# A change to a kernel

A Trainium2 kernel in raw Bass. Each change is traced through the code before it is run; then its result is given, and at the end why.

## The inputs

From the reference program:

~~~python
D_MODEL = 1024
BATCH = 1
SEQ = 256
DEPTH = 1
HEAD_DIM = 64
NSA_HEADS = 8
NSA_GROUPS = 2
NSA_REP = NSA_HEADS // NSA_GROUPS
CMP_BLOCK = 32
CMP_STRIDE = 16
CMP_HIDDEN = 256
SEL_BLOCK = 64
SEL_TOPK = 16
NSA_WINDOW = 512
NSA_QBLOCK = 128
SWA_HEADS = 8
SWA_KV_HEADS = 2
SWA_REP = SWA_HEADS // SWA_KV_HEADS
SWA_WINDOW = 128
SWA_QBLOCK = 128
D_FF = 4 * D_MODEL
NUM_BUCKETS = 32
MAX_DISTANCE = 1024
N_BIAS_HEADS = NSA_HEADS + SWA_HEADS
RMS_EPS = 1e-6
NSA_Q_DIM = NSA_HEADS * HEAD_DIM
NSA_KV_DIM = NSA_GROUPS * HEAD_DIM
SWA_Q_DIM = SWA_HEADS * HEAD_DIM
SWA_KV_DIM = SWA_KV_HEADS * HEAD_DIM
IN_SIZES = (NSA_Q_DIM,) + (NSA_KV_DIM,) * 6 + (3 * NSA_HEADS, SWA_Q_DIM, SWA_KV_DIM, SWA_KV_DIM, D_MODEL, D_MODEL)
IN_DIM = int(sum(IN_SIZES))
IN_OFFSETS = tuple(int(o) for o in np.cumsum(IN_SIZES)[:-1])
EPS = 1e-6
POOL_WINDOWS = (2, 4, 8, 16)
POOL_GROUPS = 4
POOL_WIDTH = D_MODEL // 2
POOL_GROUP_DIM = POOL_WIDTH // POOL_GROUPS
DN_HEADS = 8
CONV_WIDTH = 4
def setup_inputs(seed=0):
    out = dict(first_inputs(seed))
    for name, value in second_inputs(seed + 1).items():
        if name != "x":
            out[name + "_2"] = value
    return out
def setup_inputs(seed=0):
    import zlib
    import numpy as np
    out = dict(_drawn_inputs(seed))
    spreads = {}
    factors = {'attn_sinks': 6.288, 'dn_norm_w_2': 4.043, 'ffn_norm_w_2': 2.957}
    for name, (base, spread) in spreads.items():
        noise = np.random.default_rng([zlib.crc32(name.encode()), seed]).standard_normal(out[name].shape)
        drawn = base * np.exp(spread * noise) if base else spread * noise
        out[name] = jnp.asarray(drawn.astype(out[name].dtype))
    for name, factor in factors.items():
        out[name] = (out[name] * factor).astype(out[name].dtype)
    return out
~~~

## The kernel

This version passes the check below. Parts that the changes do not touch are left out, as marked.

~~~python
import concourse.bass as bass
from concourse import mybir
from contextlib import ExitStack
T = 256
D = 1024
EPS = 1e-6
UNITS = 465
KSL, KWN, QN0, KC, VC, TM, KSW, GA5, GB = 0, 1, 2, 6, 7, 8, 12, 30, 33
UPA, UPB, WO, MLP = 41, 45, 49, 57
XA, PGA, CK, CQVZ, PGA2, PU, PGB, DU, MX = 121, 125, 130, 138, 162, 165, 169, 177, 185
QU, DN, UP = 193, 209, 337
W1_AT = {15 + 2 * n: ("kv"[n // 4], n % 4) for n in range(8)}
# ... lines 13 to 21 left out
while _u < UP + 125:
    SLOTS.append((_u, _u + 1) if _u in PAIRS else (_u,))
    _u = SLOTS[-1][-1] + 1
SLOTS.append((UP + 125, UP + 126, UP + 127))
SLOT_OF = {u: s for s, units in enumerate(SLOTS) for u in units}
MLP_UNITS = [x for q in range(9) for x in (
    [("in", 4 * q + i) for i in range(4)] if q < 8 else []) + ([("out", q - 1, i) for i in range(4)] if q > 0 else [])]
HID = {x[1]: MLP + n for n, x in enumerate(MLP_UNITS) if x[0] == "in"}
OUT = {x[1:]: MLP + n for n, x in enumerate(MLP_UNITS) if x[0] == "out"}
CHAN = {CK + n: u for n, u in enumerate(
    [8 + h for h in range(8)] + [u for h in range(8) for u in (h, 16 + h, 24 + h)])}
# ... lines 33 to 38 stand in the diff
    if UPA + 6 <= u < UPA + 10:
        return 256
    if u == XA + 2:
# ... lines 42 to 46 left out
    if QU + 2 <= u < DN + 2:
        return 320
    return 384 if DN + 2 <= u < DN + 50 else 0
def bank_of(u):
# ... lines 51 to 75 left out
    def __init__(self, handle, steps, by=1):
        self.handle, self.by = handle, by
        self.order = list(steps)
        self.value = {s: by * (n + 1) for n, s in enumerate(self.order)}
        assert len(self.value) == len(self.order)
        self.told = 0
    def sent(self, step):
        assert self.order[self.told] == step, (step, self.order[self.told])
        self.told += 1
        return self.handle, self.by
    def at(self, step):
        return self.handle, self.value[step]
# ... lines 88 to 91 left out
    def until(self, unit, tick=0):
        while self.t < 4 * SLOT_OF[unit] + tick:
            yield
# ... lines 95 to 99 left out
def flat(x):
    return x.rearrange("p a b -> p (a b)")
# ... lines 102 to 105 left out
def half(tile):
    return slice(128 * tile, 128 * tile + 128)
def program(nc, I, out):
# ... lines 109 to 114 left out
    with ExitStack() as ctx:
        sb = lambda name, shape, dt: ctx.enter_context(nc.sbuf_tensor(name, shape, dt))
        steps = lambda name, order, by=1: Steps(ctx.enter_context(nc.semaphore(name)), order, by)
        big = sb("big", [128, 32768], F32)
        XW = sb("xw", [128, 8, 2 * T], F32R)
        GW = sb("gw", [128, 8, 2 * T], F32R)
        XH, XL, GH, GL = XW[:, :, 0:T], XW[:, :, T:2 * T], GW[:, :, 0:T], GW[:, :, T:2 * T]
        RR, RW = 4, 3
        raw = sb("raw", [128, RR, 1024], F32)
        WH = sb("wh", [128, RW, 1024], F32R)
        WL = sb("wl", [128, RW, 1024], F32R)
# ... lines 126 to 128 left out
        ET = misc[:, 0:512].rearrange("p (n t) -> p n t", n=2)
        GATE = misc[:, 512:768]
        IOTA = misc[:, 768:896]
        RS2 = misc[:, 896:900]
# ... lines 133 to 138 stand in the diff
        n = 0
        for name, w in (("mix_pre", 8), ("mix_post", 8), ("mlp_pre", 8), ("mlp_post", 8), ("mix2", 8), ("ffn", 8),
# ... lines 141 to 158 left out
        TMP = A.take(1024, T)
# ... lines 160 to 193 left out
        S = [A.take(512, T) for i in range(6)]
# ... lines 195 to 201 left out
        HRS = Z[:, 328:330]
# ... lines 203 to 205 left out
        HT = [TMP[:, i, :] for i in range(3)]
# ... lines 207 to 250 left out
        U1, U2K, UPOS, UJ = (SMALL[:, 256 * (7 + i):256 * (8 + i)].bitcast(U32).rearrange("p (t h k) -> p t h k", t=2,
                                                                                         k=16) for i in range(4))
# ... lines 253 to 259 stand in the diff
        halves = [(0, 0), (0, 1), (1, 0), (1, 1)]
        load = [steps(f"load{i}", range(i, UNITS, RR), 16) for i in range(RR)]
        early = [steps(f"early{i}", [i], 16) for i in range(2)]
        hi = steps("hi", halves + list(range(2, UNITS)))
        lo = steps("lo", halves + list(range(2, UNITS)))
        lop = steps("lo_pool", [u for u in range(UNITS) if lo_share(u)])
        unit = steps("unit", range(UP + 125))
# ... lines 267 to 278 stand in the diff
        for u in range(UP):
            if TM <= u < KSW or u in W1_AT or (MLP <= u < XA and MLP_UNITS[u - MLP][0] == "out"):
                continue
            bank_before[u] = _last.get(bank_of(u))
            _last[bank_of(u)] = u
# ... lines 284 to 351 left out
        rqD = steps("relu_sq", range(32))
# ... lines 353 to 434 left out
        tkD = steps("topk", [x for h in range(8) for x in [(h, tile, y) for tile in range(2) for y in TOP] + [
            (h, "uj"), (h, "upos")] + ([(h - 1, "red", k) for k in range(2)] if h else []) + [(h, "eq", k) for k in range(2)]]
            + ["max", "sub", (7, "red", 0), (7, "red", 1), "sum", "recip", "gate"])
        tkG = steps("topk_pool", [(h, x) for h in range(8) for x in ("pos", "f1", "j", "f2", "mul0", "mul1")])
        tkP = steps("topk_pe", ["ids", "gate"])
# ... lines 440 to 447 stand in the diff
        dnG = steps("down_pool", range(BUILD - DN, 128))
        puA = steps("part_hi", range(128))
        puD = steps("part_lo", range(128))
        oP = steps("out_pe", [(tile, k) for tile in range(2) for k in range(2)])
        fnA = steps("final_act", [(tile, x) for tile in range(2) for x in ("sq0", "sq1", "scale")])
        fnD = steps("final_dve", [(tile, x) for tile in range(2) for x in ("a", "g", "b", "scale")])
# ... lines 454 to 478 left out
        def due(first):
            return min(first + (2 if first == MLP + 63 else 3), UNITS)
        with nc.Block() as block:
# ... lines 482 to 575 left out
                        e.wait_ge(*(fnD if k else fnA).at((tile, "scale")))
# ... lines 577 to 580 left out
            def _(e):
                clock = Clock()
                def mm(o, a, b, first=True, last=True):
                    return e.matmul(o, a, b, start=first, stop=last, skip_group_check=True)
# ... lines 585 to 588 left out
                def lo_ready(u):
                    e.wait_ge(*lo.at(u))
                    if lo_share(u):
                        e.wait_ge(*lop.at(u))
# ... lines 593 to 607 left out
                def low_ready(u, k):
# ... lines 609 to 620 left out
                    elif MLP <= u < XA and MLP_UNITS[u - MLP][0] == "out" and MLP_UNITS[u - MLP][2] == 0:
                        e.wait_ge(*hD.at(4 * MLP_UNITS[u - MLP][1] + k))
                def bank_ready(u):
                    if bank_before.get(u) is not None:
                        e.wait_ge(*evacuated(bank_before[u]))
                    if u == QS_AT[0]:
                        e.wait_ge(*tmA.at((1, "gate")))
                    if u == OUT[0, 3]:
                        e.wait_ge(*stA.at(2))
                    if u == QU + 3:
                        e.wait_ge(*ogD.at(3))
                    if u == DN + 6:
                        e.wait_ge(*scA.at(6))
                def products(u, o, xh, xl, k0=0, first=True, last=True):
                    wh, wl = WH[:, u % RW, :], WL[:, u % RW, :]
                    nk = 8 if o.shape[-1] == T else 4
                    n = 0
                    for g in range(8 // nk):
                        t = o[:, T * g:T * g + T]
                        for k in range(nk):
                            c = half(k * 8 // nk + g)
                            if n == 0:
                                if first:
                                    bank_ready(u)
                                e.wait_ge(*hi.at(u))
                            if g == 0:
                                high_ready(u, k)
                            mm(t, wh[:, c], xh[:, k0 + k, :], first and n == 0, False)
                            if g == 0:
                                low_ready(u, k)
                            mm(t, wh[:, c], xl[:, k0 + k, :], False, False)
                            if n == 0:
                                lo_ready(u)
                            z = mm(t, wl[:, c], xh[:, k0 + k, :], False, last and k == nk - 1)
                            n += 1
                            if n == 8:
# ... lines 657 to 662 stand in the diff
                        for u in units:
                            o = banks[bank_of(u)][:, 0:T]
                            wh, wl = WH[:, u % RW, c], WL[:, u % RW, c]
                            if k == 0:
                                bank_ready(u)
                            if u < 2 and k % 4 == 0:
                                e.wait_ge(*hi.at((u, k // 4)))
                            elif k == 0:
                                e.wait_ge(*hi.at(u))
                            high_ready(u, k)
                            mm(o, wh, xh[:, k, :], k == 0, False)
# ... lines 674 to 680 left out
                            if k == 7:
                                z.then_inc(*unit.sent(u))
                        if k % 2:
                            yield
                def compress(u):
# ... lines 686 to 692 left out
                    e.wait_ge(*hi.at(u))
# ... lines 694 to 724 left out
                def expert_up(u):
# ... lines 726 to 729 left out
                    for tile in range(2):
# ... lines 731 to 742 left out
                        if tile == 1:
                            z.then_inc(*unit.sent(u))
                        yield
                        yield
                def last_expert_up():
                    for tile, k, n in [(0, 0, 125), (0, 1, 125), (0, 0, 126), (0, 1, 126), (0, 0, 127), (0, 1, 127)] + [
# ... lines 749 to 752 left out
                        if tile == 0 and k == 0:
                            e.wait_ge(*hi.at(u))
# ... lines 755 to 763 left out
                def stage(units):
# ... lines 765 to 770 left out
                        return products_and_compress(units)
                    if TM <= u < KSW:
# ... lines 773 to 778 stand in the diff
                    if PU <= u < PGB:
                        return products(u, b[:, :], XH, XL)
                    if MLP <= u < XA and MLP_UNITS[u - MLP][0] == "out":
                        q = MLP_UNITS[u - MLP][1]
                        return products(u, b[:, :], GH, GL, 4 * (q % 2), q == 0, q == 7)
                    if CK <= u < DU or MX <= u < QU or DN <= u:
# ... lines 785 to 882 left out
                def values(s):
                    tile, kind, c, g, heads, n, run = geometry(s)
                    nb = tile + 1
                    v = 128 * kind + 64 * g
                    if c == 0:
                        e.wait_ge(*(afD.at((run - 1, "scale")) if run else biD.at(0)))
                    if s == 0:
                        e.wait_ge(*tmA.at((1, "gate")))
                    e.wait_ge(*atC.at(s))
                    for m, h in enumerate(heads):
                        for j in range(nb):
                            z = columns(banks[6][:, 64 * h:64 * h + 64], PTS[s % 4][:, half(m * nb + j)],
                                        V[:, j, v:v + 64], j == 0, j == nb - 1)
                    z.then_inc(*atV.sent(s))
# ... lines 897 to 1041 left out
                def delta_side():
                    for x in QUADS:
                        yield from clock.until(CK + AT[x] // 4, AT[x] % 4)
                        four(x)
# ... lines 1046 to 1067 left out
                def topk_side():
                    b = banks[7]
                    yield from clock.until(QU + 61, 0)
                    e.wait_ge(*tkD.at((7, "red", 1)))
                    e.wait_ge(*scA.at(7))
                    for tile in range(2):
                        for n, src in enumerate((FP, FJ)):
                            z = e.transpose(b[:, 256 * n + 128 * tile:256 * n + 128 * tile + 128],
                                            src[:, tile, :, :].rearrange("p h k -> p (h k)"), ident[:, :])
                    z.then_inc(*tkP.sent("ids"))
                    yield from clock.until(QU + 61, 3)
                    e.wait_ge(*tkD.at("gate"))
                    e.wait_ge(*tkA.at("ids"))
                    for tile in range(2):
                        z = e.transpose(b[:, half(tile)], TS[:, tile, :, :].rearrange("p h k -> p (h k)"), ident[:, :])
                    z.then_inc(*tkP.sent("gate"))
                def build_side():
                    for g in range(NB):
                        yield from clock.until(BUILD + g, 0)
                        b = banks[(2, 7)[g % 2]]
                        if g == 0:
# ... lines 1089 to 1097 stand in the diff
                    u = units[0]
                    if u in (MLP, XA):
                        turn(1 if u == MLP else 3)
# ... lines 1101 to 1112 left out
            def _(e):
                clock = Clock()
                at = {"split": 0, "evac": 0, "after": 0}
                def act(o, x, f, **kw):
                    return e.activation(o, x, f, **kw)
                def split(end):
                    while at["split"] < end:
                        u = at["split"]
                        at["split"] += 1
                        if u < 2:
                            for k in range(2):
                                w = slice(512 * k, 512 * k + 512)
                                e.wait_ge(*(load[u] if k else early[u]).at(u))
                                act(WH[:, u, w], raw[:, u, w], AF.Copy).then_inc(*hi.sent((u, k)))
                        else:
                            e.wait_ge(*load[u % RR].at(u))
                            if u >= RW:
                                e.wait_ge(*unit.at(u - RW))
                            act(WH[:, u % RW, :], raw[:, u % RR, :], AF.Copy).then_inc(*hi.sent(u))
                def unscaled(n, c, gain):
                    act(XH[:, c, :], H[:, c, :], AF.Copy, scale=gain[:, c:c + 1]).then_inc(*xhi.sent((n, c)))
# ... lines 1134 to 1137 left out
                def spread(n):
                    e.wait_ge(*stP.at((n, "spread")))
                    act(RSB, banks[BANK_STAT[n]][:, T:2 * T], AF.Copy).then_inc(*stA.sent(n))
# ... lines 1141 to 1148 left out
                def evac(u):
                    b = banks[bank_of(u)]
                    ps = b[:, 0:T]
                    if u == KSW - 1:
                        e.wait_ge(*unit.at(u))
                        e.wait_ge(*hrD.at(0))
                        for tile in range(2):
                            b = banks[(2, 0)[tile]]
                            act(V[:, tile, :], b[:, 0:384], AF.Copy,
                                scale=RS2[:, 2 + tile:3 + tile]).then_inc(*tmA.sent((tile, "v")))
                            act(GT[:, tile, :], b[:, 384:408], AF.Tanh,
                                scale=HRS[:, tile:tile + 1]).then_inc(*tmA.sent((tile, "gate")))
                    elif WO <= u < MLP:
                        c = u - WO
                        e.wait_ge(*unit.at(u))
                        square(1, c, ps)
                        act(Y[:, c, :], ps, AF.Copy).then_inc(*evA.sent(u))
                    elif MLP <= u < XA and MLP_UNITS[u - MLP][0] == "in":
                        n = MLP_UNITS[u - MLP][1]
# ... lines 1168 to 1174 stand in the diff
                        for k in range(2):
                            square(3, 2 * i + k, b[:, T * k:T * k + T])
                    elif u in CHAN and CHAN[u] < 24:
                        x = CHAN[u]
                        n = CONV_AT[x]
                        e.wait_ge(*unit.at(u))
                        if n >= 3:
                            e.wait_ge(*siA.at(CONV[n - 3]))
                        act(CT[n % 3], ps, AF.Copy, scale=COL["conv"][:, 4 * x + 3:4 * x + 4]).then_inc(*cvA.sent(x))
                    elif u in CHAN:
                        e.wait_ge(*unit.at(u))
                        act(SZ[:, CHAN[u] - 24, :], ps, AF.Silu).then_inc(*evA.sent(u))
                    elif PGA2 <= u < PU:
                        e.wait_ge(*unit.at(u))
                        act(GA2[:, 5 + u - PGA2, :], ps, AF.Tanh, scale=0.5).then_inc(*evA.sent(u))
                    elif PGB <= u < DU:
                        e.wait_ge(*unit.at(u))
                        act(GB2[:, u - PGB, :], ps, AF.Tanh, scale=0.5).then_inc(*evA.sent(u))
# ... lines 1193 to 1199 stand in the diff
                            e.wait_ge(*evD.at(QU + 15))
                        if m < T:
                            z = act(ACTS[:, n, m:T], ps[:, m:T], AF.Gelu)
                        if m > 0:
                            if n > BUILD - DN:
# ... lines 1205 to 1210 stand in the diff
                        e.wait_ge(*evD.at(u))
                        act(x, x, AF.Tanh, scale=0.5).then_inc(*thA.sent(u))
                    elif UPB <= u < WO:
# ... lines 1214 to 1216 left out
                        act(XH[:, k, :], SA[:, k, :], AF.Copy, scale=0.5).then_inc(*yA.sent(i))
                    elif MLP <= u < XA and MLP_UNITS[u - MLP][0] == "in":
                        n = MLP_UNITS[u - MLP][1]
                        e.wait_ge(*rqD.at(n))
                        if n >= 8:
                            e.wait_ge(*unit.at(OUT[n // 4 - 2, 3]))
                        act(GH[:, n % 8, :], HT[n % 3], AF.Copy).then_inc(*hA.sent(n))
                    elif PGA <= u < CK:
                        c = u - PGA
                        e.wait_ge(*evD.at(u))
                        act(GA2[:, c, :], GA2[:, c, :], AF.Tanh, scale=0.5).then_inc(*t2A.sent(c))
# ... lines 1228 to 1237 left out
                    elif DU <= u < MX:
                        c = u - DU
                        e.wait_ge(*mgD.at(c))
                        act(GH[:, c, :], GB2[:, c, :], AF.Copy, scale=0.5).then_inc(*mgA.sent(c))
# ... lines 1242 to 1353 left out
                def scaled_side(n):
                    for c in range(8):
                        if n == 4:
                            while clock.t < PACE[c + 1]:
                                yield
                        else:
                            yield from clock.until(QU + 3 + (c + 1) // 4, (c + 1) % 4)
                        if n == 4 and c == 3:
                            e.wait_ge(*baP.at("ba"))
                        e.wait_ge(*gsM.at((n, c)))
                        act(GH[:, c, :], TMP[:, c % 2, :], AF.Copy).then_inc(*ghi.sent((n, c)))
                def pool_side():
                    for g in range(4):
                        n = AT["pool", g] + 1
                        yield from clock.until(CK + n // 4, n % 4)
                        e.wait_ge(*qdP.at(("pool", g)))
                        act(XH[:, g, :], side_bank["pool", g][:, 0:T], AF.Copy,
                            scale=COL["pool_scale"][:, g:g + 1]).then_inc(*plA.sent(g))
                def copy_four(x):
# ... lines 1373 to 1390 left out
                    else:
                        act(VN[:, 8 * i + 1:8 * i + 8:2, :], b, AF.Copy).then_inc(*reA.sent(x))
# ... lines 1393 to 1404 left out
                def delta_side():
                    for n in range(-12, 190):
                        yield from clock.until(CK + n // 4, n % 4)
                        for x in QUADS:
                            if AT[x] == n - 1 and x[0] in ("y", "v0", "s", "o0", "v1"):
                                copy_four(x)
                        for i in range(2):
                            if n == REC[i] + 9:
                                squares(i, 0)
                            if n == REC[i] + 20:
                                squares(i, 1)
                        for i in range(4):
                            if n == ORD[i // 2] + 5 + 4 * (i % 2):
                                k = slice(2 * i, 2 * i + 2)
                                e.wait_ge(*ogD.at(i))
                                act(XH[:, k, :], tokens(VB[:, 4 * i:4 * i + 4, :]), AF.Copy).then_inc(*ogA.sent(i))
                def topk_side():
                    yield from clock.until(QU + 58, 0)
                    e.wait_ge(*tkD.at("sub"))
                    act(TS, TS, AF.Exp).then_inc(*tkA.sent("exp"))
                    yield from clock.until(QU + 61, 3)
                    e.wait_ge(*tkP.at("ids"))
                    act(ET, banks[7][:, :].rearrange("p (n t) -> p n t", n=2), AF.Copy).then_inc(*tkA.sent("ids"))
# ... lines 1428 to 1450 stand in the diff
                    if n == 0:
                        e.wait_ge(*foD.at(NB - 1))
                        e.wait_ge(*fiA.at(NB - 1))
                    if n >= BUILD - DN:
                        e.wait_ge(*dnG.at(n))
                    if n >= 8:
                        e.wait_ge(*unit.at(UP + n - 8))
                    act(XH[:, s, :], ACTS[:, n, :], AF.Copy).then_inc(*puA.sent(n))
                def up_side():
                    for n in range(128):
                        yield from clock.until(DN + 125 + n, 3)
                        up_high(n)
                e.wait_ge(*one.at("ones"))
                act(misc[:, 0:1], ones[:, 0:1], AF.Copy)
                e.wait_ge(*s_cols.at(0))
                for c in range(8):
# ... lines 1467 to 1469 left out
                    if c == 1:
                        split(1)
                    if c == 3:
                        split(2)
                split(3)
# ... lines 1475 to 1481 stand in the diff
                    if u == MX:
                        split(due(u))
                    if u in FEATURES_AT:
                        features(FEATURES_AT[u])
                    if u == XA - 2:
                        e.wait_ge(*unit.at(OUT[6, 3]))
                        e.wait_ge(*s_l2.at("inv"))
                        act(BAWH, BAW, AF.Copy).then_inc(*bwA.sent(0))
                    if u > QU + 4 and u % 2 == 0 and u < QU + 21:
# ... lines 1491 to 1496 stand in the diff
                        turn(1 if u == MLP else 3)
                    split(due(u))
# ... lines 1499 to 1503 left out
                for tile in range(2):
# ... lines 1505 to 1512 left out
                    act(O[:, tile, 0:512], O[:, tile, 0:512], AF.Copy, scale=fs[:, 3:4]).then_inc(*fnA.sent((tile, "scale")))
            @block.vector
            def _(e):
                clock = Clock()
                at = {"split": 0, "evac": 0, "after": 0}
                def tt(o, a, b, f):
                    return e.tensor_tensor(o, a, b, f)
                def stt(o, a, s, b, f, g):
                    return e.scalar_tensor_tensor(o, a, s, b, f, g)
                def split(end):
                    while at["split"] < end:
                        u = at["split"]
                        at["split"] += 1
                        if u < 2:
                            for k in range(2):
                                w = slice(512 * k, 512 * k + 512)
                                e.wait_ge(*hi.at((u, k)))
                                tt(WL[:, u, w], raw[:, u, w], WH[:, u, w].bitcast(F32), ALU.subtract).then_inc(*lo.sent((u, k)))
                        else:
                            w = slice(0, 1024 - lo_share(u))
                            e.wait_ge(*hi.at(u))
                            tt(WL[:, u % RW, w], raw[:, u % RR, w], WH[:, u % RW, w].bitcast(F32),
                               ALU.subtract).then_inc(*lo.sent(u))
# ... lines 1536 to 1574 left out
                def evac(u):
                    b = banks[bank_of(u)]
                    ps = b[:, 0:T]
                    if u in (KC, VC):
# ... lines 1579 to 1581 left out
                        tt(dst[64:128, 1, 0:256], ps[64:128, :], RSB[64:128, :], ALU.mult).then_inc(*evD.sent(u))
                    elif u in W1_AT:
                        return
                    elif u < TM or KSW <= u < UPA:
# ... lines 1586 to 1594 left out
                        e.wait_ge(*unit.at(u))
# ... lines 1596 to 1599 left out
                        tt(dst, ps, RSB, ALU.mult).then_inc(*evD.sent(u))
                    elif u == KSW - 1:
                        e.wait_ge(*tmA.at((1, "gate")))
                        e.tensor_scalar(GS, GT, 1.0, 0.5, ALU.add, ALU.mult).then_inc(*gtD.sent(0))
                    elif UPA <= u < UPB:
                        i = u - UPA
                        g = flat(SA[:, 2 * i:2 * i + 2, :])
                        e.wait_ge(*unit.at(u))
                        e.wait_ge(*thA.at(GA_AT[2 * i + 1]))
                        stt(g, g, 1.0, b[:, :], ALU.add, ALU.mult).then_inc(*evD.sent(u))
                    elif UPB <= u < WO:
                        i = u - UPB
                        g, s = flat(SB[:, 2 * i:2 * i + 2, :]), flat(SA[:, 2 * i:2 * i + 2, :])
                        e.wait_ge(*unit.at(u))
                        e.wait_ge(*thA.at(GB + 2 * i + 1))
                        if i > 1:
                            e.wait_ge(*upD.at(i - 2))
# ... lines 1617 to 1622 stand in the diff
                        tt(HT[n % 3], HT[n % 3], HT[n % 3], ALU.mult).then_inc(*rqD.sent(n))
                    elif MLP <= u < XA and MLP_UNITS[u - MLP][1] == 7:
                        i = MLP_UNITS[u - MLP][2]
# ... lines 1626 to 1630 left out
                    elif XA <= u < CK:
                        dst = XAT[:, u - XA, :] if u < PGA else GA2[:, u - PGA, :]
                        e.wait_ge(*unit.at(u))
                        if u == XA:
                            e.wait_ge(*stA.at(4))
                        tt(dst, ps, RSB, ALU.mult).then_inc(*evD.sent(u))
# ... lines 1637 to 1646 left out
                    elif PU <= u < PGB:
                        i = u - PU
                        g = flat(GA2[:, 2 * i:2 * i + 2, :])
                        e.wait_ge(*unit.at(u))
                        if i == 0:
                            e.wait_ge(*t2A.at(4))
                            e.wait_ge(*evA.at(PU - 1))
                        stt(g, g, 1.0, b[:, :], ALU.add, ALU.mult).then_inc(*evD.sent(u))
# ... lines 1655 to 1776 left out
                           ST[:, tile, 3, :, None].broadcast_to([128, 8, 64]), ALU.mult).then_inc(*csD.sent(("scale", tile)))
                        e.wait_ge(*csD.at(("scale", tile)))
                        e.wait_ge(*afD.at((2 * tile + 1, "add")))
# ... lines 1780 to 1812 left out
                        tt(r, r, GS[:, tile, 8 + 8 * kind:16 + 8 * kind], ALU.mult).then_inc(*afD.sent((run, "gate")))
# ... lines 1814 to 1818 left out
                        tt(OB[:, tile, :, :], o, sc, ALU.mult).then_inc(*afD.sent((run, "scale")))
                    elif kind == 0:
                        tt(OA[:, tile, :, :], o, sc, ALU.mult).then_inc(*afD.sent((run, "scale")))
# ... lines 1822 to 1824 left out
                        tt(OA[:, tile, :, :], OA[:, tile, :, :], TMPO, ALU.add).then_inc(*afD.sent((run, "add")))
# ... lines 1826 to 1854 left out
                def scaled_side(n):
                    gain = COL["mix2" if n == 4 else "ffn"]
                    for c in range(9):
                        if n == 4:
                            while clock.t < PACE[c]:
                                yield
                        else:
                            yield from clock.until(QU + 3 + c // 4, c % 4)
                        if c < 8:
                            e.wait_ge(*stA.at(n))
                            if c > 1:
                                e.wait_ge(*glo.at((n, c - 2)))
                            stt(TMP[:, c % 2, :], H[:, c, :], gain[:, c:c + 1], RSB, ALU.mult,
                                ALU.mult).then_inc(*gsM.sent((n, c)))
                        if c:
                            e.wait_ge(*ghi.at((n, c - 1)))
                            tt(GL[:, c - 1, :], TMP[:, (c - 1) % 2, :], GH[:, c - 1, :].bitcast(F32),
                               ALU.subtract).then_inc(*glo.sent((n, c - 1)))
# ... lines 1873 to 2012 left out
                def delta_side():
# ... lines 2014 to 2066 left out
                def topk_side():
# ... lines 2068 to 2071 left out
                    for h in range(8):
# ... lines 2073 to 2094 left out
                        for n, (pos, room) in enumerate(((FP, SC[:, 4 * h:4 * h + 4, :]), (FJ, QP[:, 2 * h:2 * h + 2, :]))):
                            e.wait_ge(*tkG.at((h, "f1" if n == 0 else "f2")))
                            tt(flat(room).rearrange("p (t k i) -> p t k i", t=2, i=16),
                               pos[:, :, h, :, None].broadcast_to([128, 2, 16, 16]),
                               I16[:, None, None, :].broadcast_to([128, 2, 16, 16]),
                               ALU.is_equal).then_inc(*tkD.sent((h, "eq", n)))
# ... lines 2101 to 2106 left out
                    e.wait_ge(*tkA.at("exp"))
# ... lines 2108 to 2111 left out
                    tt(TS, TS, R8[:, :, :, None].broadcast_to([128, 2, 8, 16]), ALU.mult).then_inc(*tkD.sent("gate"))
                def build_fold_side():
                    for g in range(NB):
                        yield from clock.until(BUILD + g, 1)
                        n = BUILD + g - DN
                        t = slice(4 * g, 4 * g + 4)
                        x = ACTS[:, 0:n, t]
                        e.wait_ge(*buP.at((g, 3)))
                        e.wait_ge(*evA.at(DN + n - 1))
                        if g:
                            e.wait_ge(*dnG.at(n - 1))
                        tt(x, x, banks[(2, 7)[g % 2]][:, :].rearrange("p (t e) -> p e t", e=128)[:, 0:n, :],
# ... lines 2124 to 2138 stand in the diff
                        s = (n + 4) % 8
                        e.wait_ge(*puA.at(n))
                        tt(XL[:, s, :], ACTS[:, n, :], XH[:, s, :].bitcast(F32), ALU.subtract).then_inc(*puD.sent(n))
# ... lines 2142 to 2144 left out
                for c in range(8):
                    unscaled(0, c, COL["mix_pre"])
                    if c == 1:
                        split(1)
                    if c == 3:
# ... lines 2150 to 2156 stand in the diff
                    if u == MX:
                        split(due(u))
# ... lines 2159 to 2176 left out
                for tile in range(2):
# ... lines 2178 to 2188 left out
                    stt(O[:, tile, 512:1024], banks[4 + 2 * tile][:, :], fs[:, 3:4], FW[:, 512:1024], ALU.mult,
                        ALU.mult).then_inc(*fnD.sent((tile, "scale")))
            @block.gpsimd
            def _(e):
                clock = Clock()
                at = {"split": 0, "evac": 0}
                def tt(o, a, b, f):
                    return e.tensor_tensor(o, a, b, f)
                def split(end):
                    while at["split"] < end:
                        u = at["split"]
                        at["split"] += 1
                        if lo_share(u):
                            w = slice(1024 - lo_share(u), 1024)
                            e.wait_ge(*hi.at(u))
                            tt(WL[:, u % RW, w], raw[:, u % RR, w], WH[:, u % RW, w].bitcast(F32),
                               ALU.subtract).then_inc(*lop.sent(u))
# ... lines 2206 to 2247 left out
                def pool_side():
# ... lines 2249 to 2308 left out
                def delta_side():
# ... lines 2310 to 2336 left out
                def topk_side():
                    for h in range(8):
                        t = 26 * h + 23
                        yield from clock.until(QU + 5 + t // 4, t % 4)
                        e.wait_ge(*tkD.at((h, "upos")))
                        e.tensor_copy(FP[:, :, h, :], UPOS[:, :, h, :]).then_inc(*tkG.sent((h, "pos")))
                        e.tensor_copy(F1[:, :, h, :], U1[:, :, h, :]).then_inc(*tkG.sent((h, "f1")))
                        e.tensor_copy(FJ[:, :, h, :], UJ[:, :, h, :]).then_inc(*tkG.sent((h, "j")))
                        e.tensor_copy(F2[:, :, h, :], U2K[:, :, h, :]).then_inc(*tkG.sent((h, "f2")))
                        for n, (idx, room) in enumerate(((F1, SC[:, 4 * h:4 * h + 4, :]), (F2, QP[:, 2 * h:2 * h + 2, :]))):
                            yield
                            x = flat(room).rearrange("p (t k i) -> p t k i", t=2, i=16)
                            e.wait_ge(*tkD.at((h, "eq", n)))
                            e.wait_ge(*tkG.at((h, "f2")))
                            tt(x, x, idx[:, :, h, None, :].broadcast_to([128, 2, 16, 16]),
                               ALU.mult).then_inc(*tkG.sent((h, f"mul{n}")))
# ... lines 2353 to 2481 left out
~~~

## The check

Each version is built for the chip and then run in the instruction-level simulator with its race detector on. The run must end, and the outputs must be finite and agree with the reference within bounds. A version can fail by a data race, a semaphore race, a deadlock, NaN or inf, wrong values, a read of memory that it has not written, or a refusal by the build. The simulator fills memory that was never written with NaN and refuses most reads of bytes that still belong to an earlier tile.

## Change 1, to the kernel above

~~~diff
--- before.py
+++ after.py
@@ -33,6 +33,7 @@
 UNIT_OF_CHAN = {u: n for n, u in CHAN.items()}
 CONV = [u for u in CHAN.values() if u < 24]
 CONV_AT = {u: n for n, u in enumerate(CONV)}
+WIDE = [u for u in HID.values() if u >= MLP + 2] + [u for u in range(DN + 39, UP)]
 def lo_share(u):
     if TM + 2 <= u < UPA + 6:
         return 448
@@ -133,6 +134,7 @@
         RS4 = misc[:, 900:902]
         VG = [misc[:, 900:1028], misc[:, 1028:1156], ones[:, :], ident[:, :]]
         TG = misc[:, 1156:1412]
+        LOWS = TG
         cols = sb("cols", [128, I["cols"].shape[1]], F32)
         banks = [ctx.enter_context(nc.psum_tensor(f"bank{i}", [128, 512], F32)) for i in range(8)]
         COL = {}
@@ -253,7 +255,7 @@
         S8 = SMALL[:, 2816:2832].rearrange("p (t h) -> p t h", t=2)
         R8 = SMALL[:, 2832:2848].rearrange("p (t h) -> p t h", t=2)
         I16 = SMALL[:, 2848:2864]
-        HOT = [flat(XW[:, 2 * r:2 * r + 2, :]).rearrange("p (t n i) -> p t n i", n=2, i=128) for r in range(4)]
+        HOT = [XW[:, r, :].rearrange("p (t i) -> p t i", i=128) for r in range(4)]
         FW = big[:, 0:1024]
         O = big[:, 1024:3072].rearrange("p (t d) -> p t d", t=2)
         FS = big[:, 3072:3082]
@@ -267,12 +269,16 @@
         evD = steps("ev_dve", [u for u in range(DN) if u < TM or (KSW <= u < WO and u not in W1_AT) or XA <= u < CK or PU <= u < PGB or u >= DU])
         evA = steps("ev_act", [u for u in range(UP) if WO <= u < MLP or u in HID.values()
                                or (u in CHAN and CHAN[u] >= 24) or PGA2 <= u < PU or PGB <= u < DU or u >= DN])
+        lowA = steps("low_copied", [u for u in WIDE if u >= DN])
+        joined = steps("halves_joined", WIDE)
         tmA = steps("tm_act", [(tile, x) for tile in range(2) for x in ("v", "gate")])
         cvA = steps("conv_act", CONV)
         cvD = steps("conv_dve", [(u, j) for u in CONV for j in (2, 1, 0)])
         def evacuated(u):
             if u in CHAN and CHAN[u] < 24:
                 return cvD.at((CHAN[u], 0))
+            if u in WIDE and u < XA:
+                return joined.at(u)
             return evD.at(u) if u in evD.value else evA.at(u)
         bank_before = {}
         _last = {}
@@ -440,8 +446,7 @@
         tkA = steps("topk_act", ["exp", "ids", "gate"])
         NB = T // 4
         BUILD = DN + 54
-        hotD = steps("hot", range(NB))
-        vgA = steps("vg", [(g, j) for g in range(NB) for j in range(4)])
+        hotD = steps("hot", [(g, j, k) for g in range(NB) for j in range(4) for k in range(2)])
         buP = steps("build_pe", [(g, j) for g in range(NB) for j in range(4)])
         foD = steps("fold", range(NB))
         fiA = steps("fill", range(NB))
@@ -657,6 +662,21 @@
                                 z.then_inc(*unit.sent(u))
                             if n % 2 == 0:
                                 yield
+                def wide_products(u, x):
+                    wh, wl = WH[:, u % RW, :], WL[:, u % RW, :]
+                    o = banks[bank_of(u)]
+                    bank_ready(u)
+                    e.wait_ge(*hi.at(u))
+                    for k in range(8):
+                        c = half(k)
+                        mm(o[:, :], wh[:, c], x[:, k, :], k == 0, k == 7)
+                        if k == 0:
+                            lo_ready(u)
+                        z = mm(o[:, 0:T], wl[:, c], x[:, k, 0:T], False, k == 7)
+                        if k == 7:
+                            z.then_inc(*unit.sent(u))
+                        if k % 2:
+                            yield
                 def two_products(units, xh, xl):
                     for k in range(8):
                         c = half(k)
@@ -773,6 +793,8 @@
                         return by_token(u)
                     if u >= UP:
                         return expert_up(u)
+                    if u in WIDE:
+                        return wide_products(u, XW if u < XA else GW)
                     b = banks[bank_of(u)]
                     if UPA <= u < WO:
                         return products(u, b[:, :], GH, GL, 0 if u < UPB else 4)
@@ -1089,9 +1111,10 @@
                             e.wait_ge(*evA.at(DN + 45))
                         if g > 1:
                             e.wait_ge(*fiA.at(g - 2))
+                            e.wait_ge(*foD.at(g - 2))
                         for j in range(4):
-                            e.wait_ge(*vgA.at((g, j)))
-                            mm(b[:, half(j)], HOT[g % 4][:, j, 0, :].bitcast(F32), VG[j]).then_inc(*buP.sent((g, j)))
+                            e.wait_ge(*hotD.at((g, j, 1)))
+                            mm(b[:, half(j)], HOT[g % 4][:, j, :].bitcast(F32), VG[j]).then_inc(*buP.sent((g, j)))
                 clock.sides += [bias_side(), compress_side(), compressed_side(), attention_side(), mlp_stat_side(), gates_side(),
                                 delta_side(), residual_side(), topk_side(), build_side()]
                 for units in SLOTS[:-1]:
@@ -1168,7 +1191,10 @@
                         e.wait_ge(*unit.at(u))
                         if n >= 3:
                             e.wait_ge(*hD.at(n - 3))
-                        act(HT[n % 3], ps, AF.Relu).then_inc(*evA.sent(u))
+                        if u in WIDE:
+                            act(HT[n % 3], b[:, T:2 * T], AF.Copy).then_inc(*evA.sent(u))
+                        else:
+                            act(HT[n % 3], ps, AF.Relu).then_inc(*evA.sent(u))
                     elif MLP <= u < XA and MLP_UNITS[u - MLP][1] == 7:
                         i = MLP_UNITS[u - MLP][2]
                         e.wait_ge(*unit.at(u))
@@ -1193,7 +1219,10 @@
                     elif DN <= u < UP:
                         n = u - DN
                         m = min(max(4 * (u + 1 - BUILD), 0), T)
-                        e.wait_ge(*unit.at(u))
+                        if u in WIDE:
+                            e.wait_ge(*joined.at(u))
+                        else:
+                            e.wait_ge(*unit.at(u))
                         if n == 0:
                             e.wait_ge(*rsP.at(3))
                             e.wait_ge(*glo.at((5, 7)))
@@ -1205,6 +1234,13 @@
                                 e.wait_ge(*dnG.at(n - 1))
                             z = act(TG[:, 0:m], ps[:, 0:m], AF.Gelu)
                         z.then_inc(*evA.sent(u))
+                def low_half(u):
+                    if u - 1 in lowA.value:
+                        e.wait_ge(*joined.at(u - 1))
+                    if u > BUILD:
+                        e.wait_ge(*dnG.at(u - 1 - DN))
+                    e.wait_ge(*unit.at(u))
+                    act(LOWS, banks[bank_of(u)][:, T:2 * T], AF.Copy).then_inc(*lowA.sent(u))
                 def after(u):
                     if u in GA_AT or GB <= u < UPA:
                         x = SA[:, GA_AT.index(u), :] if u < GB else SB[:, u - GB, :]
@@ -1428,23 +1464,12 @@
                     yield from clock.until(QU + 62, 2)
                     e.wait_ge(*tkP.at("gate"))
                     act(GATE, banks[7][:, 0:256], AF.Copy).then_inc(*tkA.sent("gate"))
-                def build_scale_side():
-                    for g in range(NB):
-                        yield from clock.until(BUILD - 1 + g, 1)
-                        e.wait_ge(*hotD.at(g))
-                        if g == 0:
-                            e.wait_ge(*tkA.at("gate"))
-                        for j in range(4):
-                            if g:
-                                e.wait_ge(*buP.at((g - 1, j)))
-                            act(VG[j], HOT[g % 4][:, j, 1, :].bitcast(F32), AF.Copy,
-                                scale=GATE[:, 4 * g + j:4 * g + j + 1]).then_inc(*vgA.sent((g, j)))
                 def build_fill_side():
                     for g in range(NB):
                         yield from clock.until(BUILD + g, 2)
                         n = BUILD + g - DN
                         g4 = banks[(2, 7)[g % 2]][:, :].rearrange("p (t e) -> p e t", e=128)
-                        e.wait_ge(*foD.at(g))
+                        e.wait_ge(*buP.at((g, 3)))
                         act(ACTS[:, n:128, 4 * g:4 * g + 4], g4[:, n:128, :], AF.Copy).then_inc(*fiA.sent(g))
                 def up_high(n):
                     s = (n + 4) % 8
@@ -1475,7 +1500,7 @@
                 for c in range(8):
                     square(0, c, H[:, c, :])
                 clock.sides += [compress_side(), compressed_side(), attention_side(), mlp_stat_side(), gates_side(), scaled_side(4),
-                                pool_side(), delta_side(), scaled_side(5), topk_side(), build_scale_side(), build_fill_side(),
+                                pool_side(), delta_side(), scaled_side(5), topk_side(), build_fill_side(),
                                 up_side()]
                 for s, units in enumerate(SLOTS):
                     u = units[0]
@@ -1491,6 +1516,9 @@
                         h = (u - QU - 5) // 2
                         e.wait_ge(*scP.at(h))
                         act(flat(SC[:, 4 * h:4 * h + 4, :]), banks[(2, 7)[h % 2]][:, :], AF.Copy).then_inc(*scA.sent(h))
+                    if u - 1 in lowA.value:
+                        low_half(u - 1)
+                        split(due(u))
                     if u not in HELD:
                         catch_up(s, u in FLUSH)
                     if u in (MLP, XA):
@@ -1617,6 +1645,16 @@
                         stt(YB[i % 2], g, 1.0, b[:, :], ALU.add, ALU.mult).then_inc(*evD.sent(u))
                         e.wait_ge(*evD.at(u))
                         tt(s, s, YB[i % 2], ALU.add).then_inc(*upD.sent(i))
+                    elif u in WIDE and u < XA:
+                        n = MLP_UNITS[u - MLP][1]
+                        x = HT[n % 3]
+                        e.wait_ge(*evA.at(u))
+                        tt(x, ps, x, ALU.add).then_inc(*joined.sent(u))
+                        e.wait_ge(*joined.at(u))
+                        stt(x, x, 0.0, x, ALU.max, ALU.mult).then_inc(*rqD.sent(n))
+                    elif u in WIDE:
+                        e.wait_ge(*lowA.at(u))
+                        tt(ps, ps, LOWS, ALU.add).then_inc(*joined.sent(u))
                     elif MLP <= u < XA and MLP_UNITS[u - MLP][0] == "in":
                         n = MLP_UNITS[u - MLP][1]
                         e.wait_ge(*evA.at(u))
@@ -2124,15 +2162,21 @@
                            ALU.mult).then_inc(*foD.sent(g))
                 def build_hot_side():
                     for g in range(NB):
-                        yield from clock.until(BUILD - 2 + g, 1)
+                        yield from clock.until(BUILD - 1 + g, 1)
                         if g == 0:
                             e.wait_ge(*tkA.at("ids"))
+                            e.wait_ge(*tkA.at("gate"))
                             e.wait_ge(*unit.at(DN - 1))
                         if g >= 4:
                             e.wait_ge(*buP.at((g - 4, 3)))
-                        tt(HOT[g % 4], IOTA[:, None, None, :].broadcast_to([128, 4, 2, 128]),
-                           ET[:, :, 4 * g:4 * g + 4].rearrange("p n t -> p t n")[:, :, :, None].broadcast_to([128, 4, 2, 128]),
-                           ALU.is_equal).then_inc(*hotD.sent(g))
+                        for j in range(4):
+                            t = 4 * g + j
+                            e.tensor_scalar(HOT[g % 4][:, j, :], IOTA, ET[:, 0, t:t + 1], None,
+                                            ALU.is_equal).then_inc(*hotD.sent((g, j, 0)))
+                            if g:
+                                e.wait_ge(*buP.at((g - 1, j)))
+                            e.tensor_scalar(VG[j], IOTA, ET[:, 1, t:t + 1], GATE[:, t:t + 1],
+                                            ALU.is_equal, ALU.mult).then_inc(*hotD.sent((g, j, 1)))
                 def up_side():
                     for n in range(128):
                         yield from clock.until(DN + 125 + n, 3)
@@ -2150,7 +2194,7 @@
                         split(2)
                 split(3)
                 clock.sides += [bias_side(), half_rs_side(), compress_side(), compressed_side(), attention_side(), mlp_stat_side(), gates_side(),
-                                scaled_side(4), delta_side(), scaled_side(5), topk_side(), build_fold_side(), build_hot_side(),
+                                scaled_side(4), delta_side(), scaled_side(5), topk_side(), build_hot_side(), build_fold_side(),
                                 up_side()]
                 for s, units in enumerate(SLOTS):
                     u = units[0]
~~~

### Trace

1. Hunks in order.
   - `WIDE` lists `HID` units from `MLP+2` on, and units `DN+39` to `UP-1`.
   - `LOWS` aliases `TG`, `misc[:,1156:1412]`.
   - `HOT[r]` shrinks to `XW[:, r, :]`, viewed as 4 x 128.
   - Semaphores `lowA` and `joined` appear. `vgA` goes. `hotD` counts (g, j, k).
   - `evacuated` returns `joined` for wide MLP units.
   - PE gains `wide_products` and its dispatch. Its build adds a `foD(g-2)` wait and waits `hotD(g,j,1)`.
   - ACT copies the low half for MLP units, gains `low_half`, waits `joined` before the DN Gelu, and loses `build_scale_side`. `build_fill_side` waits `buP` instead of `foD`. A `low_half` plus `split` enters the slot loop.
   - DVE joins halves, writes both `HOT` and `VG`, and runs the hot side before the fold side, one slot later.

2. `wide_products` arithmetic. `XW[:, k, :]` holds XH in columns 0:256 and XL in 256:512. `mm(o[:, :], wh[:, c], x[:, k, :], k == 0, k == 7)` puts wh·xh in the left half and wh·xl in the right, 512 fp32 columns or one 2 KiB bank. `mm(o[:, 0:T], wl...)` adds wl·xh on the left. At k=0 the first matmul starts, clearing and writing the bank; the second has start False and adds. At k=7 the second matmul signals `unit`, and the Trainium skill's TensorE page says matmuls complete in program order. The sum of both halves equals the old three products.

3. Are operands ready without `high_ready` and `low_ready`? Units `MLP` and `MLP+1` stay on the old path, which walks k=0..7 with both waits before `MLP+2` on the same queue. For GW, units DN to DN+38 run first. The bodies of the two helpers are partly left out, but inputs are unchanged between those units. `hi` and `lo` waits remain for the weights.

4. Does the right half destroy another tenant? `bank_of` is left out. `bank_ready` makes `OUT[0,3]` wait `stA.at(2)`, which places that statistic in an output bank. For DN, `DN+6` waits `scA.at(6)`, a bank 2 score, and build g=0 waits `evA.at(DN+45)`. `topk_side` uses bank 7 at `QU+61` = 254 = DN+45, with `scA.at(7)` as its bank guard, so no DN unit is shown there. Nothing printed contradicts the wider output.

5. MLP evacuation. ACT waits `unit(u)` and, for n>=3, `hD(n-3)`, then copies `b[:, T:2*T]` to `HT[n % 3]`. DVE waits `evA(u)`, adds `ps`, and signals `joined`. Then it waits `joined` and computes max(x,0)·x, the square of the ReLU. For n=2, slot 2 is fresh; n=5 waits hD(2); n=35 waits hD(32). Bank reuse waits `joined(u)`, which follows both reads. The same-engine read-after-write has its wait.

6. DN evacuation. For u=DN+39, `low_half` runs at slot DN+40, waits `unit`, writes LOWS and signals `lowA`. DVE adds LOWS into `ps` and signals `joined`. ACT waits `joined` and applies Gelu. A VectorE fp32 write to PSUM is legal, and only one tensor input is in PSUM. The next low half waits the previous `joined`. The last one, u=UP-1, is taken when the loop reaches `UP`.

7. Does LOWS collide with TG? At u=BUILD=DN+54, m=4, so Gelu writes TG[:,0:4] after `joined(BUILD)`, which ended DVE's read. At u=BUILD+1, `low_half` waits `dnG.at(54)`, the pool's reader. In the middle, u=DN+90 waits dnG(89); the last, u=DN+127, waits dnG(126). `dnG` starts at 54, so every key exists. Other aliases of `misc` columns 1156 up, if any, are in omitted lines.

8. Can the ACT-DVE loop hang? At slot u+1 ACT issues `low_half(u)`, then `split(due(u+1))`, then `catch_up`. DVE may sit in its own split awaiting `hi(u+3)`; ACT's split now comes ahead of the Gelu that waits `joined(u)`. Splitting u+3 waits `unit(u)`, which `low_half` has met. `dnG(u-1)` needs `evA(u-1)`, expected in the prior slot. `catch_up` and `HELD` are left out, so that placement is not shown in full, but no printed cycle appears.

9. HOT and VG. `tensor_scalar` takes `ET[:, 0, t:t+1]`, a [P,1] fp32 pointer, with `is_equal`. The second form takes two fp32 pointers, ET and GATE, with `is_equal` then `mult`; the product equals the old scaled one-hot. ET and GATE are covered by `tkA.at("ids")` and `tkA.at("gate")`. GATE is written at QU+62 = DN+46, before BUILD-1 = DN+53. `VG[3]` overwrites `ident`; the gate transposes precede `tkA gate` through `tkP`. g=0 needs `unit(DN-1)` for XW. g=1 waits `buP(0,j)` per VG. g=4 reuses HOT[0] after `buP(0,3)`. g=63 reuses HOT[3] after `buP(59,3)`. PE waits `hotD(g,j,1)`, whose count includes (g,j,0).

10. Build order. DVE hot(g) at slot BUILD-1+g tick 1 needs buP(g-1), issued by PE at tick 0 of the same slot. Fold(g-1) then follows at that tick. PE g needs foD(g-2) and fiA(g-2), both from slot BUILD+g-2. No cycle. `up_high(0)` still waits foD(63) and fiA(63), so HOT's readers are finished before XH is rewritten.

11. Fill against fold. Both now wait `buP.at((g, 3))`. Fold writes `ACTS[:, 0:n, t]` and fill writes `ACTS[:, n:128, t]`: for g=0 experts 0..53 and 54..127, for g=63 experts 0..116 and 117..127. They are disjoint. PE's reuse of the bank waits both. Could reading itself conflict? ACT reads experts n:128 and DVE 0:n of the same bank, and nothing orders the reads any more. The skill's PSUM page says two engines reading one bank and quadrant together raise `PSUM_COLLISION` on silicon. This exposure remains open. As memory accesses they are two reads, with no changed byte between them; whether the check's detector counts that as a conflict is not settled by the code.

12. Weighing. Values, counts, operands and buffer reuse close. The LOWS/TG sharing, the riskiest new write, is closed by `e.wait_ge(*dnG.at(u - 1 - DN))` with the `joined` wait. The one real exposure is the unordered pair of bank reads in step 11. Since neither access writes the bank, a pass is narrowly more likely; a bank conflict is the leading way to fail, and a hang through omitted `catch_up` lines comes next.

Verdict before the run: it passes the check (chance of passing: 58 in 100).

### Result

The version failed with a data race.

~~~text
PsumBankConflict: PSUM bank conflict (core 0): DVE READ(bank2) and the earlier Activation READ(bank2) both use PSUM bank 2, partitions 0-31, and nothing orders them: the earlier instruction is Activation instruction #798 and engine DVE is only synchronized with Activation instructions through #797.
Prior Instruction I-15261 : ACT Activation wait:S[build_pe]>=4 out=[dt.float32@big_set+13824:[[32768, 128], [256, 74], [1, 4]]] in=[dt.float32@bank2_set+54:[[512, 128], [1, 74], [128, 4]], 0, 1, 0] func=ActivationFunctionType.Copy  update:S[fill]++1
Current Instruction I-19320 : DVE TensorTensor wait:S[ev_act]>=113 out=[dt.float32@big_set:[[32768, 128], [256, 54], [1, 4]]] in=[dt.float32@big_set:[[32768, 128], [256, 54], [1, 4]], dt.float32@bank2_set:[[512, 128], [1, 54], [128, 4]]] op=AluOpType.mult  update:S[fold]++1
~~~

## Trying a fix

Step 11 found it: Activation #798 is `fiA(0)` reading bank 2 experts 54 to 127 and the DVE instruction is `foD(0)`, which waits only for `ev_act`>=113, the Gelu of `DN+53`. Restoring the fill's `foD.at(g)` wait orders each pair, bank 7 included.

~~~diff
--- before.py
+++ after.py
@@ -1470,5 +1470,5 @@
                         n = BUILD + g - DN
                         g4 = banks[(2, 7)[g % 2]][:, :].rearrange("p (t e) -> p e t", e=128)
-                        e.wait_ge(*buP.at((g, 3)))
+                        e.wait_ge(*foD.at(g))
                         act(ACTS[:, n:128, 4 * g:4 * g + 4], g4[:, n:128, :], AF.Copy).then_inc(*fiA.sent(g))
                 def up_high(n):
~~~

`foD(g)` follows `buP(g,3)`, so the fill reads finished products after DVE has left the bank. DVE issues fold g after hot g+1, which needs only `buP(g,j)`. Fold 0 needs `evA(DN+53)`, which the message places before the fill on Activation, so no cycle shows there. Later folds need `dnG`, whose waits are left out. A later hang around `dnG` or `catch_up`, or a fault hidden behind this one, is the remaining risk; a pass is likelier. Chance of passing: 82 in 100.

The patched version passed the check.

With `foD.at(g)` back the check finds no unordered bank reads; no run on a chip is shown. It cures the fault and gives up the fill's overlap with its fold. PE's added `foD.at(g - 2)` is now implied by `fiA.at(g - 2)`. Two corrections: the fold also waits `buP.at((g, 3))`, and from g=3 hot g+1 also needs `buP` of (g-3, 3).

## Why change 1 failed

The rule comes from the message and from the Trainium skill's PSUM page, which includes reads against reads: overlapping ScalarE and VectorE reads of one bank and quadrant raise `PSUM_COLLISION` and mostly return wrong data. By that page, a chip can show this when the two reads overlap in time; near the edge of the overlap the data can be wrong even without the error. Before the change, the fill's wait on its own fold protected these lines.

The trace in hindsight. Step 11 left the pair open: "whether the check's detector counts that as a conflict is not settled by the code". Step 12 made a pass likelier because "neither access writes the bank". That assumed that a read pair needs a writer to be a fault, although the PSUM page just cited includes reads against reads. The removed `foD.at(g)` wait, with both sides now on `buP.at((g, 3))`, showed the missing order before any run.

Step 5 is also wrong: "n=35 waits hD(32)". `MLP_UNITS` gives `in` units only for q below 8, so n ends at 31, which uses `HT[1]` and waits `hD(28)`. The conclusion about slot reuse stands. Step 8 writes `dnG(u-1)` where the key is the expert number `u - 1 - DN`.

To carry over. When a change moves or removes a wait, look for an order between every two accesses by different engines among TensorE, ScalarE and VectorE to one PSUM bank and quadrant, two reads included. Disjoint columns and the absence of a write do not make the pair safe in a shared quadrant.
